# A change to a kernel

A Trainium2 kernel in Tile. Each change is traced through the code before it is run; then its result is given, and at the end why.

## The inputs

From the reference program:

~~~python
D_MODEL = 1024
BATCH = 1
SEQ = 256
DEPTH = 2
CHUNK = 64
Q_BLOCK = 128
N_A_LAYERS = (DEPTH + 1) // 2
N_B_LAYERS = DEPTH - N_A_LAYERS
A_HEADS = 16
A_HEAD_DIM = D_MODEL // A_HEADS
B_HEADS = 16
NOPE_DIM = 64
ROPE_DIM = 32
V_DIM = 64
Q_RANK = 768
KV_RANK = 256
ROPE_THETA = 10000.0
N_EXPERTS = 16
N_GROUPS = 4
EXPERTS_PER_GROUP = N_EXPERTS // N_GROUPS
GROUP_SCORE_TOP = 2
TOP_K = 2
D_EXPERT = 512
EPS = 1e-6
kernel_name = "fox_mla_yoco_grouped_moe_adaln"
_drawn_inputs = setup_inputs
def setup_inputs(seed: int = 0) -> dict:
    key = jax.random.key(seed)
    ks = iter(jax.random.split(key, 40))
    f32 = jnp.float32
    D = D_MODEL
    def w(shape, fan_in, gain=1.0):
        return gain * fan_in ** -0.5 * jax.random.normal(next(ks), shape, f32)
    def gain(shape):
        return 1.0 + 0.05 * jax.random.normal(next(ks), shape, f32)
    def small(shape, s):
        return s * jax.random.normal(next(ks), shape, f32)
    x = jax.random.normal(next(ks), (BATCH, SEQ, D), f32)
    c = jax.random.normal(next(ks), (BATCH, D), f32)
    offset = jax.random.randint(next(ks), (BATCH, 1), 0, 4096, dtype=jnp.int32)
    positions = (jnp.arange(SEQ, dtype=jnp.int32)[None, :] + offset).astype(jnp.int32)
    return {
        "x": x,
        "c": c,
        "positions": positions,
        "a_norm_g": gain((N_A_LAYERS, D)),
        "a_w_in": w((N_A_LAYERS, D, 3 * D + A_HEADS), D),
        "a_b_f": jax.random.uniform(next(ks), (N_A_LAYERS, A_HEADS), f32, 1.0, 5.0),
        "a_w_o": w((N_A_LAYERS, D, D), D),
        "kv_norm_g": gain((D,)),
        "kv_w_mod": w((D, 2 * D), D, 0.5),
        "kv_b_mod": small((2 * D,), 0.02),
        "kv_w_down": w((D, KV_RANK + ROPE_DIM), D),
        "kv_latent_g": gain((KV_RANK,)),
        "kv_w_up": w((KV_RANK, B_HEADS * (NOPE_DIM + V_DIM)), KV_RANK),
        "b_norm_g": gain((N_B_LAYERS, D)),
        "b_w_dq": w((N_B_LAYERS, D, Q_RANK), D),
        "b_q_norm_g": gain((N_B_LAYERS, Q_RANK)),
        "b_w_uq": w((N_B_LAYERS, Q_RANK, B_HEADS * (NOPE_DIM + ROPE_DIM)), Q_RANK),
        "b_w_o": w((N_B_LAYERS, B_HEADS * V_DIM, D), B_HEADS * V_DIM),
        "w_mod": w((DEPTH, D, 6 * D), D, 0.5),
        "b_mod": small((DEPTH, 6 * D), 0.02),
        "ffn_norm_g": gain((DEPTH, D)),
        "router_w": w((D, N_EXPERTS), D),
        "router_bias": small((N_EXPERTS,), 0.01),
        "exp_w_gate": w((DEPTH, N_EXPERTS, D, D_EXPERT), D),
        "exp_w_up": w((DEPTH, N_EXPERTS, D, D_EXPERT), D),
        "exp_w_down": w((DEPTH, N_EXPERTS, D_EXPERT, D), D_EXPERT),
        "final_norm_g": gain((D,)),
    }
def setup_inputs(seed=0):
    import zlib
    import numpy as np
    out = dict(_drawn_inputs(seed))
    spreads = {}
    factors = {'kv_norm_g': 4.281,
     'kv_b_mod': 5.277,
     'kv_latent_g': 4.096,
     'b_norm_g': 8.0,
     'b_q_norm_g': 8.0}
    for name, (base, spread) in spreads.items():
        noise = np.random.default_rng([zlib.crc32(name.encode()), seed]).standard_normal(out[name].shape)
        drawn = base * np.exp(spread * noise) if base else spread * noise
        out[name] = __import__('jax').numpy.asarray(drawn.astype(out[name].dtype))
    for name, factor in factors.items():
        out[name] = (out[name] * factor).astype(out[name].dtype)
    return out
~~~

## The kernel

This version passes the check below. Parts that the changes do not touch are left out, as marked.

~~~python
import math
from contextlib import ExitStack
import numpy as np
import concourse.bass as bass
import concourse.tile as tile
from concourse import mybir
from concourse._compat import with_exitstack
import concourse._compat as _compat
def _warn_once_fixed(msg, *args, **kwargs):
    kwargs.pop("level", None)
    pass
_compat.warn_once_per_call_stack = _warn_once_fixed
_compat.log.warn_once_per_call_stack = _warn_once_fixed
try:
    import concourse.bass as _b
# ... lines 16 to 25 left out
D = 1024
S = 256
T = S // 128
H = 16
HD = 64
ROPE = 32
QR = 768
KVR = 256
E = 16
EG = 4
F = 512
EPS = 1e-6
# ... lines 38 to 45 stand in the diff
for _k, _w in _PACK:
    _AT[_k] = (_n, _n + _w)
    _n += _w
NPACK = _n
@with_exitstack
def trunk_kernel(ctx, tc, A, out):
    nc = tc.nc
    V, SC, PL, PE = nc.vector, nc.scalar, nc.gpsimd, nc.tensor
    cst = ctx.enter_context(tc.tile_pool(name="cst", bufs=1))
    big = ctx.enter_context(tc.tile_pool(name="big", bufs=1))
    wk = ctx.enter_context(tc.tile_pool(name="wk", bufs=2))
    sm = ctx.enter_context(tc.tile_pool(name="sm", bufs=4))
    wp = ctx.enter_context(tc.tile_pool(name="wp", bufs=NB))
    psp = ctx.enter_context(tc.tile_pool(name="psp", bufs=1, space=bass.MemoryType.PSUM))
# ... lines 60 to 67 stand in the diff
    def moe_items(l):
        items = []
        for i in range(E // 2):
            for nm in ("g", "u"):
                w = A["exp_w_gate" if nm == "g" else "exp_w_up"]
                for c in range(2):
                    for e in range(2):
                        r = w[l, 2 * i + e].rearrange("(p k) n -> p k n", k=8)
                        items.append(((nm, l, i, c, e), r[:, 4 * c:4 * c + 4, :]))
            for c in range(2):
                for e in range(2):
# ... lines 79 to 84 stand in the diff
            plan(*it)
            while n < min(len(side), int((i + 1) * per + 1e-6)):
                plan(*side[n])
                n += 1
        for it in side[n:]:
            plan(*it)
    W0, W1, KVM = A["w_mod"][0], A["w_mod"][1], A["kv_w_mod"]
    for it in mod_unit("sc1_0", W0, D) + mod_unit("sh1_0", W0, 0):
        plan(*it)
# ... lines 94 to 110 stand in the diff
    r = A["b_w_dq"][0].rearrange("(p k) n -> p k n", k=8)
    u = A["kv_w_up"].rearrange("(p k) (a n) -> p k a n", k=2, a=2)
    q = A["b_w_uq"][0].rearrange("(p k) n -> p k n", k=6)
    for j in range(4):
        plan(("dq", j), r[:, 2 * j:2 * j + 2, :])
    def kvu(g):
        return ("kvu", g), u[:, :, :, 256 * g:256 * g + 256]
    plan(*kvu(0))
    for j in range(3):
        plan(("uqr", j), q[:, 2 * j:2 * j + 2, D:D + 512])
    main = []
    for g in range(4):
# ... lines 123 to 171 stand in the diff
            _, name, j = key
            w = get(key)
            if j == 0:
                macc[name] = big.tile([128, D], F32, name="macc", bufs=2)
            acc = macc[name]
            for kk in range(2):
                k = 2 * j + kk
                if k == 0:
# ... lines 180 to 188 stand in the diff
    nc.sync.dma_start(pack, A["pack"])
    def pk(name):
        return pack[:, _AT[name][0]:_AT[name][1]]
    x = cst.tile([128, T, D], F32, name="x")
# ... lines 193 to 202 stand in the diff
    lgcol, qgcol, bf, rbias = pk("lg"), pk("qg"), pk("bf"), pk("rb")
    iop = cst.tile([128, 128], I32, name="iop")
    nc.gpsimd.iota(iop, pattern=[[1, 128]], base=0, channel_multiplier=-1)
    ident = cst.tile([128, 128], F32, name="ident")
    V.tensor_scalar(ident, iop, 0.0, None, op0=ALU.is_equal)
    ones = cst.tile([128, 256], F32, name="ones")
    V.memset(ones, 1.0)
    strictb = cst.tile([128, 128], BF16, name="strictb")
    V.tensor_scalar(strictb, iop, 0.0, None, op0=ALU.is_gt)
    onesb = cst.tile([128, 128], BF16, name="onesb")
    V.memset(onesb, 1.0)
# ... lines 214 to 230 left out
    V.tensor_scalar(fMB, pmh, 80.0, None, op0=ALU.is_equal)
# ... lines 232 to 234 left out
    V.tensor_scalar(fB, fA, -1.0, 1.0, op0=ALU.mult, op1=ALU.add)
# ... lines 236 to 240 left out
    SC.activation(cact, pk("ccol"), AF.Silu)
# ... lines 242 to 245 left out
    for i, f in enumerate(INV_FREQ):
        nc.gpsimd.memset(invf[:, i:i + 1], float(f))
    def rotary():
# ... lines 249 to 253 left out
        for _ in range(2):
            V.tensor_scalar(rn, ang, 1.0 / (2 * math.pi), 12582912.0, op0=ALU.mult, op1=ALU.add)
            V.tensor_scalar(rn, rn, 12582912.0, None, op0=ALU.subtract)
            for cpart in TWO_PI:
                V.scalar_tensor_tensor(ang, rn, -cpart, ang, op0=ALU.mult, op1=ALU.add)
# ... lines 259 to 261 left out
        V.tensor_tensor(cosT, cosT, cosT, op=ALU.mult)
        V.tensor_scalar(cosT, cosT, -2.0, 1.0, op0=ALU.mult, op1=ALU.add)
    finish_at = {}
    M = {}
    def fin_col(name, b, bias, gain=None):
        acc = macc.pop(name)
        r_ = cst.tile([128, 8], F32, name="c_" + name)
        ps = bank(b)
        for k in range(8):
            PE.matmul(ps[:, k:k + 1], acc[:, k::8], ones[:, 0:1], start=True, stop=True)
        V.tensor_tensor(r_, ps[:, 0:8], bias, op=ALU.add)
# ... lines 273 to 284 stand in the diff
            PE.matmul(ps, ones[:, 0:128], acc[:, 512 * h:512 * h + 512], start=True, stop=True)
            SC.activation(g_[:, 512 * h:512 * h + 512], ps, AF.Copy)
        M[name] = g_
    def fin_router(l, G, sh, b):
        rwG = wk.tile([128, 8, E], F32, name="rwG", bufs=1)
        V.tensor_tensor(rwG, rw, M[G][:, :, None].to_broadcast([128, 8, E]), op=ALU.mult)
        ps = bank(b)
        for k in range(8):
            PE.matmul(ps[:, 0:E], M[sh][:, k:k + 1].to_broadcast([128, 128]), rw[:, k, :], start=k == 0, stop=k == 7)
        zc = wk.tile([128, E], F32, name="zc", bufs=1)
        V.tensor_copy(zc, ps[:, 0:E])
        M["router", l] = (rwG, zc)
    def split(src, lo_eng):
        dims = src.shape[1:]
        n_ = 1
        for d_ in dims:
            n_ *= d_
        hi = big.tile([128, 512], F32R, name="wh", bufs=4)
        lo = big.tile([128, 512], F32R, name="wl", bufs=4)
        def view(t_):
            v_ = t_[:, :n_]
# ... lines 306 to 311 left out
        SC.activation(hi, src, AF.Copy)
        lo_eng.tensor_tensor(lo, src, hi.bitcast(F32), op=ALU.subtract)
# ... lines 314 to 318 left out
    def rstd(xn, t):
        ss = sm.tile([128, 2], F32, name="ss")
        rs = sm.tile([128, 1], F32, name="rs")
        for h in range(2):
            cs = slice(512 * h, 512 * h + 512)
            SC.activation(xn[:, t, cs], x[:, t, cs], AF.Square, accum_out=ss[:, h:h + 1])
        V.tensor_tensor(rs, ss[:, 0:1], ss[:, 1:2], op=ALU.add)
        V.tensor_scalar(rs, rs, 1.0 / D, EPS, op0=ALU.mult, op1=ALU.add)
        PL.tensor_tensor(rs, rs, mhalf[:, 0:1], op=ALU.pow)
        return rs
    def normalise():
        xn = big.tile([128, T, D], F32, name="xn", tag="o8")
        rs = [rstd(xn, t) for t in range(T)]
        for t in range(T):
            V.tensor_scalar(xn[:, t, :], x[:, t, :], rs[t], None, op0=ALU.mult)
        return xn, rs
    def turn(src, stride, nk, outs, banks):
        for kk in range(0, nk, 2):
            ps = bank(banks[(kk // 2) % len(banks)])
            for k in (kk, kk + 1):
                for t in range(T):
                    o = (k - kk) * 256 + t * 128
                    PE.transpose(ps[:, o:o + 128], src[:, t, k::stride], ident)
            psv = ps.rearrange("p (a b) -> p a b", a=2)
            for dst, G, sh, pair in outs:
                d_ = dst[kk // 2]
                if G is None:
                    if kk % 4:
                        V.tensor_copy(d_, psv)
                    else:
                        SC.activation(d_, psv, AF.Copy)
                    continue
                hf = wk.tile([128, 2, S], F32, name="hf", tag="t2", bufs=3) if pair else d_
                for i, k in enumerate((kk, kk + 1)):
                    if i:
                        V.tensor_scalar(hf[:, i], psv[:, i], G[:, k:k + 1],
                                        None if sh is None else sh[:, k:k + 1], op0=ALU.mult,
                                        **({} if sh is None else {"op1": ALU.add}))
                    elif sh is None:
                        SC.activation(hf[:, i], psv[:, i], AF.Copy, scale=G[:, k:k + 1])
                    else:
                        SC.activation(hf[:, i], psv[:, i], AF.Identity, scale=G[:, k:k + 1], bias=sh[:, k:k + 1])
                if pair:
                    SC.activation(d_[:, 0], hf, AF.Copy)
                    (PL if kk % 4 else V).tensor_tensor(d_[:, 1], hf, d_[:, 0].bitcast(F32), op=ALU.subtract)
    def parts(name, nk=8):
        t_ = big.tile([128, 2, nk, S], F32R, name=name, tag="h16")
        return t_, [t_[:, :, kk:kk + 2, :] for kk in range(0, nk, 2)]
    SL = (slice(0, 128), slice(128, 384))
    def att_scores(hl, qa, ka, mask, scale, b):
# ... lines 369 to 375 stand in the diff
            V.tensor_tensor_reduce(y[:, SL[i]], ps[:, SL[i]], mask[:, 128 - 128 * i:256], scale=1.0, scalar=-3.0e38,
                                   op0=ALU.add, op1=ALU.max, accum_out=m[:, i:i + 1])
        V.tensor_scalar(m, m, -scale, None, op0=ALU.mult)
        for i in range(2):
            SC.activation(y[:, SL[i]], y[:, SL[i]], AF.Exp, scale=scale, bias=m[:, i:i + 1],
                          accum_out=s_[:, i:i + 1])
        V.reciprocal(s_, s_)
        for i in range(2):
            V.tensor_scalar(y[:, SL[i]], y[:, SL[i]], s_[:, i:i + 1], None, op0=ALU.mult)
        return y
    def att_turn(h, y, b):
# ... lines 387 to 393 stand in the diff
            SC.activation(pT, ps[:, 0:384], AF.Copy)
        return pT
    def att_pv(pTs, v, dst, b):
        ps = bank(b)
        for pr in range(2):
            for e in range(2):
                hl = 2 * pr + e
                d_ = ps[64 * e:64 * e + 64, 256 * pr:256 * pr + 256]
                PE.matmul(d_, v[:, 0, 64 * hl:64 * hl + 64], pTs[hl][:, 0:256], start=True, stop=False)
            for e in range(2):
                hl = 2 * pr + e
                d_ = ps[64 * e:64 * e + 64, 256 * pr + 128:256 * pr + 256]
                PE.matmul(d_, v[:, 1, 64 * hl:64 * hl + 64], pTs[hl][:, 256:384], start=False, stop=True)
        SC.activation(dst, ps.rearrange("p (a b) -> p a b", a=2), AF.Copy)
    def attention(mask, scale, proj, name, gname):
        oT = big.tile([128, 8, S], F32, name="oT", tag="o8")
# ... lines 410 to 413 left out
        def turns():
            for hl in range(4):
                pTs[hl] = att_turn(hl, ys.pop(hl), 4 + hl % 2)
        def pv(g, b):
            att_pv([pTs.pop(hl) for hl in range(4)], qkv[g][2], oT[:, 2 * g:2 * g + 2, :], b)
# ... lines 419 to 426 left out
        ohl = big.tile([128, 2, 8, S], F32R, name="ohl", tag="h16")
        def osplit(a, b, eng):
            SC.activation(ohl[:, 0, a:b, :], oT[:, a:b, :], AF.Copy)
            eng.tensor_tensor(ohl[:, 1, a:b, :], oT[:, a:b, :], ohl[:, 0, a:b, :].bitcast(F32), op=ALU.subtract)
        for g in range(3):
            osplit(2 * g, 2 * g + 2, PL if g == 1 else V)
        pieces = [(t, half) for t in range(T) for half in range(2)]
        accs = {p_: bank(b) for p_, b in zip(pieces, (0, 7, 1, 6))}
        ws = {}
        for hp in range(8):
            if hp == 6:
# ... lines 438 to 443 stand in the diff
                    for t in range(T):
                        mm3(accs[t, half], [ohl[:, j, hp, 128 * t:128 * t + 128] for j in range(2)], ws[hp, half],
                            hp == 0, False)
            if hp < 6 and hp % 2:
                done((name, hp // 2))
        for t, half in pieces:
            for hp in (6, 7):
                mm3(accs[t, half], [ohl[:, j, hp, 128 * t:128 * t + 128] for j in range(2)], ws[hp, half],
                    False, hp == 7)
# ... lines 453 to 459 stand in the diff
        V.tensor_scalar(dst[0:64, 0:4:2, :], src[0:64], scale, None, op0=ALU.mult)
        SC.activation(dst[0:64, 1:4:2, :], src[64:128], AF.Copy, scale=scale)
    R = slice(64, 96)
    def new_qkv(keys=True):
        qa = big.tile([128, 4, S], F32, name="qa", bufs=2)
        ka = big.tile([128, 4, S], F32, name="ka", bufs=2) if keys else None
        v = big.tile([128, T, 256], F32, name="v", bufs=2)
        return qa, ka, v
    ring = {"n": 0}
# ... lines 469 to 475 stand in the diff
            for c in range(2):
                ps = bank(2 + 2 * t + c)
                for kk in range(4):
                    PE.transpose(ps[:, 128 * kk:128 * kk + 128], x[:, t, 4 * c + kk::8], ident)
                xT = big.tile([128, 4, 128], F32, name="xT", tag="wh", bufs=4)
                if c:
                    V.tensor_copy(xT, ps.rearrange("p (k q) -> p k q", k=4))
                else:
                    SC.activation(xT, ps.rearrange("p (k q) -> p k q", k=4), AF.Copy)
# ... lines 485 to 490 stand in the diff
            V.scalar_tensor_tensor(zz[:, t, :], z[t][:, 0:E], rs[t], zc, op0=ALU.mult, op1=ALU.add)
        sc = wk.tile([128, T, E], F32, name="rsc", bufs=1)
        SC.activation(sc, zz, AF.Sigmoid)
        xst = big.tile([128, 2, T, D], F32R, name="xs", tag="h16")
        xs = {(j, t): xst[:, j, t, :] for j in range(2) for t in range(T)}
        for t in range(T):
            SC.activation(xs[0, t], xn[:, t, :], AF.Copy)
            for h, eng in enumerate((PL, V if t else PL)):
                cs_ = slice(512 * h, 512 * h + 512)
                eng.tensor_tensor(xs[1, t][:, cs_], xn[:, t, cs_], xs[0, t][:, cs_].bitcast(F32), op=ALU.subtract)
        TG = T * 4
        sel = wk.tile([128, TG, EG], F32, name="rsel", bufs=1)
        V.tensor_tensor(sel.rearrange("p (t g) e -> p t (g e)", t=T), sc,
                        rbias[:, None, :].to_broadcast([128, T, E]), op=ALU.add)
# ... lines 505 to 508 left out
        V.tensor_tensor(ce, other, mine, op=ALU.is_equal)
        V.tensor_tensor(cm, other, mine, op=ALU.is_gt)
        V.tensor_tensor(ce, ce, U[:, None, :, :].to_broadcast([128, TG, EG, EG]), op=ALU.mult)
        V.tensor_tensor(cm, cm, ce, op=ALU.add)
        rank = wk.tile([128, TG, EG], F32, name="rrank", bufs=1)
        V.tensor_reduce(rank, cm, axis=AX.X, op=ALU.add)
        duo = wk.tile([128, TG, EG], F32, name="rduo", bufs=1)
        V.scalar_tensor_tensor(duo, rank, 2.0, sel, op0=ALU.is_lt, op1=ALU.mult)
        gs = wk.tile([128, T, 4], F32, name="rgs", bufs=1)
        g8 = gs.rearrange("p t g -> p (t g)")
        V.tensor_reduce(g8, duo, axis=AX.X, op=ALU.add)
        gm = wk.tile([128, T], F32, name="rgm", bufs=1)
        V.tensor_reduce(gm, gs, axis=AX.X, op=ALU.max)
        V.tensor_tensor(gs, gs, gm[:, :, None].to_broadcast([128, T, 4]), op=ALU.is_equal)
        V.tensor_tensor(gs, gs, first[:, None, :].to_broadcast([128, T, 4]), op=ALU.mult)
        V.tensor_reduce(gm, gs, axis=AX.X, op=ALU.max)
# ... lines 525 to 534 left out
        V.scalar_tensor_tensor(pos, pp[:, 0:32].rearrange("p (t e) -> p t e", t=T), 1.0, mask,
                               op0=ALU.add, op1=ALU.mult)
        P = [big.tile([128, E, CAP], F32R, name="P", tag="ka", bufs=2) for t in range(T)]
# ... lines 538 to 543 left out
        V.tensor_tensor(comb, sc, mask, op=ALU.mult)
        wsum = wk.tile([128, T], F32, name="rwsum", bufs=1)
        V.tensor_reduce(wsum, comb, axis=AX.X, op=ALU.add)
# ... lines 547 to 553 left out
        V.tensor_reduce(cmax, cnt, axis=AX.X, op=ALU.max)
# ... lines 555 to 558 left out
        cs = wk.tile([128, E // 2], F32, name="rcs", bufs=1)
        yh = big.tile([128, 2, D], F32R, name="yh", tag="o8")
        XG, PT = {}, {}
        def pair(t, i):
            return P[t][:, 2 * i:2 * i + 2, :].rearrange("p e s -> p (e s)")
        def fold(i, ps, k0):
            for kk in range(4):
                k = k0 + kk
                src = ps[:, 128 * kk:128 * kk + 128]
                if kk % 2:
                    V.tensor_scalar(XG[i][:, k, :], src, G[:, k:k + 1], sh[:, k:k + 1],
                                    op0=ALU.mult, op1=ALU.add)
                else:
                    SC.activation(XG[i][:, k, :], src, AF.Identity, scale=G[:, k:k + 1], bias=sh[:, k:k + 1])
        def gather_rows(i):
            rows = big.tile([128, D], F32, name="rows", tag="qa", bufs=2)
            XG[i] = big.tile([128, 8, 128], F32, name="XG", tag="qa", bufs=2)
            for half in range(2):
                cs_ = slice(512 * half, 512 * half + 512)
                ps = bank(4 + half)
                for n in range(4):
                    PE.matmul(ps, pair(n // 2, i), xs[n % 2, n // 2][:, cs_], start=n == 0, stop=n == 3)
                if half:
                    V.tensor_copy(rows[:, cs_], ps)
                else:
                    SC.activation(rows[:, cs_], ps, AF.Copy)
            for half in range(2):
                ps = bank(2 + half)
                for kk in range(4):
                    PE.transpose(ps[:, 128 * kk:128 * kk + 128], rows[:, 4 * half + kk::8], ident)
                fold(i, ps, 4 * half)
        def gather(i, half, b):
            ps = bank(b)
            if half == 0:
                XG[i] = big.tile([128, 8, 128], F32, name="XG", tag="qa", bufs=2)
            for kk in range(4):
                k = 4 * half + kk
# ... lines 596 to 601 left out
            fold(i, ps, 4 * half)
        def slots(i, b):
# ... lines 604 to 609 left out
            PT[i] = wk.tile([128, T, 128], F32R, name="PT")
            V.tensor_copy(PT[i], ps[:, 0:256].rearrange("p (t q) -> p t q", t=T))
            for e in range(2):
                V.tensor_copy(cs[64 * e:64 * e + 64, i:i + 1], ps[64 * e:64 * e + 64, 256 + e:257 + e])
# ... lines 614 to 625 left out
        acc = {}
        def scatter(i, halves=(0, 1)):
            for half in halves:
                for t in range(T):
                    if i == 0:
                        acc[t, half] = bank(2 * t + half)
                    for j in range(2):
                        PE.matmul(acc[t, half], PT[i][:, t, :], yh[:, j, 512 * half:512 * half + 512],
                                  start=i == 0 and j == 0, stop=i == E // 2 - 1 and j == 1)
        gather_rows(0)
        regs = None
        for i in range(E // 2):
            pg = wide("g", i, 4)
            sg = wk.tile([128, F], F32, name="sg", tag="t2", bufs=3)
# ... lines 640 to 646 stand in the diff
            a = wk.tile([128, F], F32, name="act", tag="t2", bufs=3)
            V.scalar_tensor_tensor(a, sg, cs[:, i:i + 1], pu, op0=ALU.mult, op1=ALU.mult)
            if i:
                scatter(i - 1)
            pa = bank(4)
            for k in range(4):
                PE.transpose(pa[:, 128 * k:128 * k + 128], a[:, k::4], ident)
            aT = wk.tile([128, 4, 128], F32, name="aT", tag="t2", bufs=3)
            pav = pa.rearrange("p (a b) -> p a b", a=4)
            SC.activation(aT[:, 0:2], pav[:, 0:2], AF.Copy)
            V.tensor_copy(aT[:, 2:4], pav[:, 2:4])
            if i < E // 2 - 1:
                gather(i + 1, 0, 5)
            for half in range(2):
                py = bank(6 + half)
                cs_ = slice(512 * half, 512 * half + 512)
                for e in range(2):
                    get(("d", l, i, half, e))
                for k in range(4):
                    for e in range(2):
                        PE.matmul(py[64 * e:64 * e + 64, :], aT[:, k, 64 * e:64 * e + 64],
                                  live["d", l, i, half, e][:, k, :], start=k == 0, stop=k == 3)
                for e in range(2):
                    done(("d", l, i, half, e))
                if half == 0 and i < E // 2 - 1:
# ... lines 672 to 678 stand in the diff
            scatter(E // 2 - 1, (half,))
            cs_ = slice(512 * half, 512 * half + 512)
            for t in range(T):
                V.tensor_tensor(x[:, t, cs_], x[:, t, cs_], acc[t, half], op=ALU.add)
        vmax = nc.values_load(cmaxi[0:1, 0:1], min_val=0, max_val=S)
        with tc.If(vmax > CAP):
            rest = wk.tile([128, T, E], F32, name="rrest", bufs=1)
            V.tensor_scalar(rest, pos, float(CAP), None, op0=ALU.is_gt)
            V.tensor_tensor(rest, rest, comb, op=ALU.mult)
            xr = big.tile([128, T, D], F32, name="xr", tag="o8")
            for t in range(T):
                V.tensor_tensor(xr[:, t, :], xs[0, t].bitcast(F32), xs[1, t].bitcast(F32), op=ALU.add)
            hT = [big.tile([128, 2, S], F32, name="hT", tag="wl", bufs=4) for _ in range(4)]
            turn(xr, 8, 8, [(hT, G, sh, False)], (0, 1, 2, 3))
            for e in range(E):
                ve = nc.values_load(cnti[0:1, e:e + 1], min_val=0, max_val=S)
                with tc.If(ve > CAP):
                    for t in range(T):
                        ps2 = {}
                        for nm, b in (("g", 0), ("u", 1)):
                            ps2[nm] = bank(b)
                            w = A["exp_w_gate" if nm == "g" else "exp_w_up"][l, e].rearrange("(p k) n -> p k n", k=8)
                            for c in range(4):
                                wt = big.tile([128, 2, F], F32, name="wt", tag="qa", bufs=2)
# ... lines 703 to 707 left out
                        sg = wk.tile([128, F], F32, name="sg", tag="t2", bufs=3)
                        SC.activation(sg, ps2["g"], AF.Silu)
                        a = wk.tile([128, F], F32, name="act", tag="t2", bufs=3)
# ... lines 711 to 713 left out
                            PE.transpose(pa[:, 128 * k:128 * k + 128], a[:, k::4], ident)
                        aT = wk.tile([128, 4, 128], F32, name="aT", tag="t2", bufs=3)
                        V.tensor_copy(aT, pa.rearrange("p (a b) -> p a b", a=4))
                        py = [bank(3), bank(4)]
                        w = A["exp_w_down"][l, e].rearrange("(p k) n -> p k n", k=4)
                        for k in range(4):
                            wt = big.tile([128, D], F32, name="wt", tag="qa", bufs=2)
                            nc.sync.dma_start(wt, w[:, k, :])
                            for half in range(2):
                                PE.matmul(py[half], aT[:, k, :], wt[:, 512 * half:512 * half + 512],
                                          start=k == 0, stop=k == 3)
# ... lines 725 to 737 stand in the diff
    fin_col("sc1_0", 6, bcol[0][:, 1, :], pk("ga"))
    fin_col("sh1_0", 6, bcol[0][:, 0, :])
    h2, h2p = parts("h2")
    turn(xn, 8, 8, [(h2p, M["sc1_0"], M["sh1_0"], True)], (0, 1, 2, 3))
    pf = bank(6)
    for c in range(2):
        wfs = split(get("wf")[:, 4 * c:4 * c + 4, :], V)
        for kk in range(4):
            k = 4 * c + kk
            mm3(pf[0:96, 0:256], [w_[:, kk, :] for w_ in wfs], [h2[:, j, k, :] for j in range(2)], k == 0, k == 7)
    done("wf")
    zf = wk.tile([128, S], F32, name="zf", bufs=1)
    ef = wk.tile([128, S], F32, name="ef", bufs=1)
    V.tensor_scalar(zf[R], pf[R, 0:256], bf[R], None, op0=ALU.add)
# ... lines 752 to 754 left out
    V.scalar_tensor_tensor(zf[R], zf[R], 0.0, ef[R], op0=ALU.min, op1=ALU.subtract)
    V.tensor_tensor_scan(ef[R], ones[R, 0:256], zf[R], 0.0, op0=ALU.mult, op1=ALU.add)
    def proj_a(g, part, qkv):
        if part == 0:
            qa, ka, v = new_qkv()
            V.tensor_scalar(qa[R, :, :], ef[R, None, :].to_broadcast([32, 4, S]), fA[R], fB[R],
                            op0=ALU.mult, op1=ALU.add)
            for hl in range(4):
                h = 4 * g + hl
                V.tensor_scalar(ka[R, hl, :], ef[R], fMA[R, h:h + 1], fMB[R, h:h + 1], op0=ALU.mult, op1=ALU.add)
            for j, dst, scl in ((0, qa, HD ** -0.5), (1, ka, 1.0)):
                ps = ring_bank()
                w = get(("in", g, j))
                for blk in range(2):
                    for c in range(2):
                        ws = split(w[:, 4 * c:4 * c + 4, 128 * blk:128 * blk + 128], PL)
# ... lines 771 to 777 left out
        ps = [ring_bank(), ring_bank()]
        w = get(("in", g, 2))
        for c in range(4):
            ws = split(w[:, 2 * c:2 * c + 2, :], PL)
            for kk in range(2):
                k = 2 * c + kk
                for t in range(T):
                    mm3(ps[t][:, 0:256], [h2[:, i, k, 128 * t:128 * t + 128] for i in range(2)],
                        [w_[:, kk, :] for w_ in ws], k == 0, k == 7)
        done(("in", g, 2))
# ... lines 788 to 801 stand in the diff
    def rms_small(srcs, n, dst):
        sq = sm.tile([128, len(srcs)], F32, name="sq")
        o = 0
        for i, s_ in enumerate(srcs):
            w_ = s_.shape[-1]
            SC.activation(dst[:, o:o + w_], s_, AF.Square, accum_out=sq[:, i:i + 1])
            o += w_
        for i in range(1, len(srcs)):
            V.tensor_tensor(sq[:, 0:1], sq[:, 0:1], sq[:, i:i + 1], op=ALU.add)
        V.tensor_scalar(sq[:, 0:1], sq[:, 0:1], 1.0 / n, EPS, op0=ALU.mult, op1=ALU.add)
        nc.gpsimd.tensor_tensor(sq[:, 0:1], sq[:, 0:1], mhalf[:, 0:1], op=ALU.pow)
        o = 0
        for s_ in srcs:
            w_ = s_.shape[-1]
            V.tensor_scalar(dst[:, o:o + w_], s_, sq[:, 0:1], None, op0=ALU.mult)
            o += w_
    ckv = wk.tile([128, T, KVR], F32, name="ckv", tag="t2", bufs=3)
# ... lines 819 to 821 left out
    for k in range(8):
        ws = split(get(("kvd", k // 4))[:, k % 4, :], PL if k % 2 else V)
# ... lines 824 to 836 left out
    V.tensor_tensor(krr[:, :, 16:32], krr[:, :, 16:32], tr[:, :, 1], op=ALU.add)
# ... lines 838 to 844 left out
    cq = big.tile([128, T, QR], F32, name="cq", tag="o8")
    pq = [(bank(0), bank(1)), (bank(2), bank(3))]
    for k in range(8):
        for j, n in ((0, 512), (1, 256)):
            ws = split(get(("dq", k // 2))[:, k % 2, 512 * j:512 * j + n], V if j == 0 and k % 2 else PL)
# ... lines 850 to 855 left out
    def kv_part(g):
        qa, ka, v = new_qkv(g < 2)
        if g < 2:
            kas.append(ka)
# ... lines 860 to 865 left out
        wn, wv = split(w[:, :, 0, :], PL), split(w[:, :, 1, :], PL)
# ... lines 867 to 885 left out
    qr = [big.tile([128, 512], F32, name="qr", tag="yb", bufs=2) for t in range(T)]
    pr_ = [bank(0), bank(1)]
    for j in range(3):
        for kk in range(2):
            k = 2 * j + kk
            ws = split(get(("uqr", j))[:, kk, :], PL if kk else V)
# ... lines 892 to 894 left out
    for t in range(T):
        src = pr_[t].rearrange("p (h a r) -> p h a r", h=H, a=2)
        dst = qr[t].rearrange("p (h a r) -> p h a r", h=H, a=2)
        tmp = wk.tile([128, 512], F32, name="qt", tag="t2", bufs=3).rearrange("p (h a r) -> p h a r", h=H, a=2)
        cb = cosT[:, t, None, None, :].to_broadcast([128, H, 2, 16])
        sb_ = sinT[:, t, None, None, :].to_broadcast([128, H, 2, 16])
        V.tensor_tensor(dst, src, cb, op=ALU.mult)
        V.tensor_tensor(tmp, src, sb_, op=ALU.mult)
        V.tensor_tensor(dst[:, :, 0], dst[:, :, 0], tmp[:, :, 1], op=ALU.subtract)
        V.tensor_tensor(dst[:, :, 1], dst[:, :, 1], tmp[:, :, 0], op=ALU.add)
    def proj_b(g, part, qkv):
# ... lines 906 to 918 left out
        ps = ring_bank()
        w = get(("uq", g))
        for blk in range(2):
            for c in range(2):
                ws = split(w[:, 3 * c:3 * c + 3, 128 * blk:128 * blk + 128], PL)
                for kk in range(3):
                    k = 3 * c + kk
                    mm3(ps[:, 256 * blk:256 * blk + 256], [w_[:, kk, :] for w_ in ws],
                        [cqT[:, i, k, :] for i in range(2)], k == 0, k == 5)
        done(("uq", g))
# ... lines 929 to 943 stand in the diff
    parts, rest = [], 2.0 * math.pi
    for _ in range(3):
        e = math.floor(math.log2(rest))
        q = 2.0 ** (e - 7)
        p = math.floor(rest / q) * q
        parts.append(p)
        rest -= p
    parts.append(float(np.float32(rest)))
    return parts
TWO_PI = _two_pi_parts()
_INS = ["x", "positions", "a_w_in", "a_w_o", "kv_w_mod", "kv_w_down", "kv_w_up", "b_w_dq", "b_w_uq", "b_w_o",
        "w_mod", "b_mod", "exp_w_gate", "exp_w_up", "exp_w_down", "final_norm_g"]
def kernel(**inputs):
    import concourse.bacc as _bacc
    from concourse.bass_utils import run_bass_kernel_spmd as _run
    inputs = {k: np.asarray(v) for k, v in inputs.items()}
    nc = _bacc.Bacc("TRN2", target_bir_lowering=False, num_devices=1)
    arrays, args = {}, {}
    def add(name, a):
        a = np.ascontiguousarray(a)
        arrays[f"in_{name}_dram"] = a
        args[name] = nc.dram_tensor(f"in_{name}_dram", a.shape, mybir.dt.from_np(a.dtype), kind="ExternalInput").ap()
# ... lines 966 to 968 left out
    def cols(v):
        return v.reshape(-1, 128, v.shape[-1] // 128).transpose(1, 0, 2).reshape(128, -1)
    wf = inputs["a_w_in"][0][:, 3 * D:].reshape(128, 8, H)
    bf = inputs["a_b_f"][0].reshape(H, 1)
    z = np.zeros((128, 1), np.float32)
    small = {
        "ccol": cols(inputs["c"]),
        "bcol0": cols(inputs["b_mod"][0].reshape(6, D)),
        "bcol1": cols(inputs["b_mod"][1].reshape(6, D)),
        "kvb": cols(inputs["kv_b_mod"].reshape(2, D)),
# ... lines 979 to 981 left out
        "gb": cols(inputs["b_norm_g"]),
# ... lines 983 to 989 left out
    for name in _INS:
# ... lines 991 to 995 left out
        add(name, a)
    add("pack", np.concatenate([small[k] for k, _ in _PACK], axis=1))
    add("w_f", np.concatenate([np.zeros((128, 8, 64), np.float32), wf, wf], axis=2).reshape(128, 8 * 96))
    out = nc.dram_tensor("out_0_dram", (1, S, D), F32, kind="ExternalOutput").ap()
# ... lines 1000 to 1003 left out
~~~

## The check

Each version is built for the chip and then run in the instruction-level simulator with its race detector on. The run must end, and the outputs must be finite and agree with the reference within bounds. A version can fail by a data race, a semaphore race, a deadlock, NaN or inf, wrong values, a read of memory that it has not written, or a refusal by the build. The simulator fills memory that was never written with NaN and refuses most reads of bytes that still belong to an earlier tile. Tile gives a tile its slot at its first write; tiles of one tag take their slots in the order in which the code first writes them, while other ready work may be reordered; a deadlock over slots is found when the kernel is built.

## Change 1, to the kernel above

~~~diff
--- before.py
+++ after.py
@@ -38,8 +38,7 @@
 CAP = 64
 NEG = -1.0e30
 NB = 10
-NEARLY = 16
-NMID = 12
+SPAT = (10, 11, 12, 13)
 _PACK = [("ccol", 8), ("bcol0", 48), ("bcol1", 48), ("kvb", 16), ("ga", 8), ("gf0", 8), ("gf1", 8), ("gb", 8),
          ("gkv", 8), ("lg", 2), ("qg", 6), ("bf", 1), ("rb", 16), ("rw", 128)]
 _AT, _n = {}, 0
@@ -60,8 +59,8 @@
     def bank(i):
         return psp.tile([128, 512], F32, name=f"b{i}", tag=f"b{i}")
     stream = []
-    def plan(name, src):
-        stream.append((name, src))
+    def plan(name, src, tags=None):
+        stream.append((name, src, tags))
     def mod_unit(name, w, c0):
         r = w.rearrange("(p k) n -> p k n", k=8)
         return [(("mod", name, j), r[:, 2 * j:2 * j + 2, c0:c0 + D]) for j in range(4)]
@@ -79,6 +78,19 @@
                     r = A["exp_w_down"][l, 2 * i + e].rearrange("(p k) n -> p k n", k=4)
                     items.append((("d", l, i, c, e), r[:, :, 512 * c:512 * c + 512]))
         return items
+    class Pieces:
+        def __init__(self, tiles):
+            self.tiles = tiles
+        def __getitem__(self, at):
+            return self.tiles[at[1]][at[0], at[2]]
+    SPARE = (("at",) * 4, ("at", "at", "v", "v"), ("wl",) * 4, ("wh",) * 4)
+    def plan_moe(l, side):
+        items = moe_items(l)
+        for i, it in enumerate(items):
+            if i == 8:
+                for s_ in side:
+                    plan(*s_)
+            plan(*it, SPARE[SPAT.index(i)] if i in SPAT else None)
     def weave(main, side, per):
         n = 0
         for i, it in enumerate(main):
@@ -94,17 +106,16 @@
     plan("wf", A["w_f"].rearrange("p (k n) -> p k n", k=8))
     win = A["a_w_in"][0].rearrange("(p k) n -> p k n", k=8)
     main = [(("in", g, j), win[:, :, j * D + 256 * g:j * D + 256 * g + 256]) for g in range(4) for j in range(3)]
-    side = (mod_unit("g1_0", W0, 2 * D) + mod_unit("sc2_0", W0, 4 * D) + mod_unit("sh2_0", W0, 3 * D)
-            + mod_unit("g2_0", W0, 5 * D) )
+    side = (mod_unit("g1_0", W0, 2 * D) + mod_unit("sc2_0", W0, 4 * D) + mod_unit("sh2_0", W0, 3 * D))
     weave(main, side, len(side) / len(main))
     wo = A["a_w_o"][0].rearrange("(k p) n -> p k n", p=128)
     for j in range(4):
         plan(("wo0", j), wo[:, 2 * j:2 * j + 2, :])
     side = (mod_unit("sc_kv", KVM, D) + mod_unit("sh_kv", KVM, 0)
             + mod_unit("sc1_1", W1, D) + mod_unit("sh1_1", W1, 0))
-    for it in side[:NEARLY]:
+    for it in side:
         plan(*it)
-    weave(moe_items(0), side[NEARLY:], max(1, 16 - NEARLY) / 88)
+    plan_moe(0, mod_unit("g2_0", W0, 5 * D))
     r = A["kv_w_down"].rearrange("(p k) n -> p k n", k=8)
     for j in range(2):
         plan(("kvd", j), r[:, 4 * j:4 * j + 4, :])
@@ -123,49 +134,72 @@
         main.append((("uq", g), q[:, :, 256 * g:256 * g + 256]))
         if g < 3:
             main.append(kvu(g + 1))
-    side = (mod_unit("g1_1", W1, 2 * D) + mod_unit("sc2_1", W1, 4 * D) + mod_unit("sh2_1", W1, 3 * D)
-            + mod_unit("g2_1", W1, 5 * D))
+    side = (mod_unit("g1_1", W1, 2 * D) + mod_unit("sc2_1", W1, 4 * D) + mod_unit("sh2_1", W1, 3 * D))
     wo = A["b_w_o"][0].rearrange("(k p) n -> p k n", p=128)
-    weave(main, side[:NMID], NMID / len(main))
+    weave(main, side, len(side) / len(main))
     for j in range(4):
         plan(("wo1", j), wo[:, 2 * j:2 * j + 2, :])
-    for it in side[NMID:]:
-        plan(*it)
-    for it in moe_items(1):
-        plan(*it)
+    plan_moe(1, mod_unit("g2_1", W1, 5 * D))
     live = {}
-    state = {"issued": 0, "used": 0}
+    state = {"issued": 0, "used": 0, "held": 0}
     macc = {}
-    def issue(n):
-        while state["issued"] < min(n, len(stream)):
-            name, src = stream[state["issued"]]
-            shp = src.shape[1:]
-            n_ = 1
-            for d_ in shp:
-                n_ *= d_
-            t = wp.tile([128, 2048], F32, name="w", tag="w")
-            v = t[:, :n_]
-            if len(shp) == 2:
-                v = v.rearrange("p (a b) -> p a b", a=shp[0])
+    spare = []
+    def issue():
+        while state["issued"] < len(stream):
+            name, src, tags = stream[state["issued"]]
+            if tags is None:
+                if state["held"] == NB:
+                    return
+                state["held"] += 1
+                n_ = math.prod(src.shape[1:])
+                t = wp.tile([128, 2048], F32, name="w", tag="w")
+                v = t[:, :n_]
+                if len(src.shape) == 3:
+                    v = v.rearrange("p (a b) -> p a b", a=src.shape[1])
+                    nc.sync.dma_start(v, src)
+                else:
+                    v = v.rearrange("p (a b c) -> p a b c", a=src.shape[1], b=src.shape[2])
+                    for a_ in range(src.shape[1]):
+                        nc.sync.dma_start(v[:, a_], src[:, a_])
+                live[name] = v
             else:
-                v = v.rearrange("p (a b c) -> p a b c", a=shp[0], b=shp[1])
-            if len(shp) == 3:
-                for a_ in range(shp[0]):
-                    nc.sync.dma_start(v[:, a_], src[:, a_])
-            else:
-                nc.sync.dma_start(v, src)
-            live[name] = v
+                if not spare or spare[0] != tags:
+                    return
+                spare.pop(0)
+                pool = {"at": (wk, 6), "v": (big, 2), "wl": (big, 4), "wh": (big, 4)}
+                tiles = [pool[g][0].tile([128, 512], F32, name="w4", tag=g, bufs=pool[g][1]) for g in tags]
+                for i, t in enumerate(tiles):
+                    nc.sync.dma_start(t, src[:, i, :])
+                live[name] = Pieces(tiles)
             state["issued"] += 1
+    def give(i):
+        spare.append(SPARE[i])
+        issue()
     def get(name):
-        while name not in live:
-            issue(state["issued"] + 1)
+        assert name in live, name
         return live[name]
+    def drop():
+        name, _, tags = stream[state["used"]]
+        del live[name]
+        state["used"] += 1
+        if tags is None:
+            state["held"] -= 1
+        issue()
     def done(name):
         assert stream[state["used"]][0] == name, (stream[state["used"]][0], name)
-        del live[name]
-        state["used"] += 1
-        issue(state["used"] + NB)
+        drop()
         mods()
+    brows = {"g1_0": (0, 2), "g2_0": (0, 5), "g1_1": (1, 2), "g2_1": (1, 5)}
+    rows = {}
+    def add_row(name, acc, j):
+        l, i = brows[name]
+        if j in (1, 2):
+            cs = slice(512 * (j - 1), 512 * j)
+            V.tensor_tensor(acc[0:1, cs], acc[0:1, cs], rows.pop(name), op=ALU.add)
+        if j in (0, 1):
+            row = wk.tile([1, 512], F32, name="brow", bufs=1)
+            nc.gpsimd.dma_start(row, A["b_mod"][l, i * D + 512 * j:i * D + 512 * j + 512].rearrange("(o n) -> o n", o=1))
+            rows[name] = row
     def mods():
         while state["used"] < len(stream) and stream[state["used"]][0][0] == "mod":
             key = stream[state["used"]][0]
@@ -180,9 +214,9 @@
                     V.tensor_scalar(acc, w[:, kk, :], cact[:, 0:1], None, op0=ALU.mult)
                 else:
                     V.scalar_tensor_tensor(acc, w[:, kk, :], cact[:, k:k + 1], acc, op0=ALU.mult, op1=ALU.add)
-            del live[key]
-            state["used"] += 1
-            issue(state["used"] + NB)
+            if name in brows:
+                add_row(name, acc, j)
+            drop()
             if j == 3 and name in finish_at:
                 finish_at.pop(name)()
     pack = cst.tile([128, NPACK], F32, name="pack")
@@ -193,10 +227,9 @@
     xin = A["x"][0].rearrange("(t p) d -> p t d", p=128)
     posi = cst.tile([128, T], I32, name="posi")
     nc.sync.dma_start(posi, A["positions"][0].rearrange("(t p) -> p t", p=128))
-    issue(2)
     for t in range(T):
         nc.scalar.dma_start(x[:, t, :], xin[:, t, :])
-    issue(NB)
+    issue()
     bcol = [pk(f"bcol{l}").rearrange("p (j k) -> p j k", k=8) for l in range(2)]
     kvb = pk("kvb").rearrange("p (j k) -> p j k", k=8)
     rw = pk("rw").rearrange("p (k n) -> p k n", k=8)
@@ -273,12 +306,8 @@
         if gain is not None:
             V.scalar_tensor_tensor(r_, r_, 1.0, gain, op0=ALU.add, op1=ALU.mult)
         M[name] = r_
-    def fin_bc(name, b, brow, tag):
+    def fin_bc(name, b, tag):
         acc = macc.pop(name)
-        for h in range(2):
-            row = wk.tile([1, 512], F32, name="brow", tag="t2", bufs=3)
-            nc.gpsimd.dma_start(row, brow[512 * h:512 * h + 512].rearrange("(o n) -> o n", o=1))
-            V.tensor_tensor(acc[0:1, 512 * h:512 * h + 512], acc[0:1, 512 * h:512 * h + 512], row, op=ALU.add)
         g_ = big.tile([128, D], F32, name=tag)
         for h in range(2):
             ps = bank(b)
@@ -369,7 +398,7 @@
         ps = bank(b)
         PE.matmul(ps[:, 0:128], qa[0:96, hl, 0:128], ka[0:96, hl, 0:128], start=True, stop=True)
         PE.matmul(ps[:, 128:384], qa[0:96, hl, 128:256], ka[0:96, hl, 0:256], start=True, stop=True)
-        y = wk.tile([128, 384], F32, name="yatt", bufs=4)
+        y = wk.tile([128, 384], F32, name="yatt", tag="at", bufs=6)
         m = sm.tile([128, 2], F32, name="matt")
         s_ = sm.tile([128, 2], F32, name="satt")
         for i in range(2):
@@ -387,7 +416,7 @@
         ps = bank(b)
         for j in range(3):
             PE.transpose(ps[:, 128 * j:128 * j + 128], y[:, 128 * j:128 * j + 128], ident)
-        pT = wk.tile([128, 384], F32, name="pT", bufs=4)
+        pT = wk.tile([128, 384], F32, name="pT", tag="at", bufs=6)
         if h % 4 == 3:
             V.tensor_copy(pT, ps[:, 0:384])
         else:
@@ -438,6 +467,8 @@
                 turns()
                 pv(3, 2)
                 osplit(6, 8, V)
+                give(0)
+                give(1)
             for half in range(2):
                 ws[hp, half] = split(get((name, hp // 2))[:, hp % 2, 512 * half:512 * half + 512], V if hp < 1 else PL)
                 if hp < 6:
@@ -453,7 +484,8 @@
             cs = slice(512 * half, 512 * half + 512)
             tmp = wk.tile([128, 512], F32, name="otmp", tag="t2", bufs=3)
             V.tensor_tensor(tmp, accs[t, half], M[gname][:, cs], op=ALU.mult)
-            V.tensor_tensor(x[:, t, cs], x[:, t, cs], tmp, op=ALU.add)
+            (V if t else PL).tensor_tensor(x[:, t, cs], x[:, t, cs], tmp, op=ALU.add)
+        give(2)
         done((name, 3))
     def head_rows(ps, dst, scale):
         src = ps.rearrange("p (a b) -> p a b", a=2)
@@ -469,7 +501,11 @@
     def ring_bank():
         ring["n"] += 1
         return bank((0, 1, 7)[ring["n"] % 3])
-    def moe(l, G, sh, g2):
+    def final_gain():
+        M["fg"] = big.tile([128, D], F32, name="fg", tag="g1")
+        src = A["final_norm_g"]
+        nc.gpsimd.dma_start(M["fg"], bass.AP(tensor=src.tensor, offset=src.offset, ap=[[0, 128], [1, D]]))
+    def moe(l, G, sh):
         rwG, zc = M["router", l]
         z = [bank(6), bank(7)]
         for t in range(T):
@@ -485,6 +521,7 @@
                 for kk in range(4):
                     PE.matmul(z[t][:, 0:E], xT[:, kk, :], rwG[:, 4 * c + kk, :],
                               start=c == 0 and kk == 0, stop=c == 1 and kk == 3)
+        give(3)
         xn, rs = normalise()
         zz = wk.tile([128, T, E], F32, name="rzz", bufs=1)
         for t in range(T):
@@ -640,7 +677,9 @@
             SC.activation(sg, pg, AF.Silu)
             if i == 0:
                 slots(0, 6)
-                if l == 0:
+                if l:
+                    final_gain()
+                else:
                     with tc.issue_after(late):
                         rotary()
             pu = wide("u", i, 5)
@@ -672,7 +711,7 @@
                     gather(i + 1, 1, 4)
                     slots(i + 1, 5)
                 yb = big.tile([128, 512], F32, name="yb", bufs=2)
-                V.tensor_tensor(yb, py, g2[:, cs_], op=ALU.mult)
+                V.tensor_tensor(yb, py, M[f"g2_{l}"][:, cs_], op=ALU.mult)
                 SC.activation(yh[:, 0, cs_], yb, AF.Copy)
                 V.tensor_tensor(yh[:, 1, cs_], yb, yh[:, 0, cs_].bitcast(F32), op=ALU.subtract)
         for half in range(2):
@@ -725,13 +764,15 @@
                         for half in range(2):
                             cs_ = slice(512 * half, 512 * half + 512)
                             yb = big.tile([128, 512], F32, name="yb", bufs=2)
-                            V.tensor_tensor(yb, py[half], g2[:, cs_], op=ALU.mult)
+                            V.tensor_tensor(yb, py[half], M[f"g2_{l}"][:, cs_], op=ALU.mult)
                             V.tensor_tensor(x[:, t, cs_], x[:, t, cs_], yb, op=ALU.add)
-    finish_at["g1_0"] = lambda: fin_bc("g1_0", 6, A["b_mod"][0, 2 * D:3 * D], "g1")
+    finish_at["g1_0"] = lambda: fin_bc("g1_0", 6, "g1")
     finish_at["sc2_0"] = lambda: fin_col("sc2_0", 6, bcol[0][:, 4, :], pk("gf0"))
     finish_at["sh2_0"] = lambda: (fin_col("sh2_0", 6, bcol[0][:, 3, :]), fin_router(0, "sc2_0", "sh2_0", 6))
-    finish_at["g2_0"] = lambda: fin_bc("g2_0", 6, A["b_mod"][0, 5 * D:6 * D], "g2")
+    finish_at["g2_0"] = lambda: fin_bc("g2_0", 6, "g2")
     finish_at["sc_kv"] = lambda: fin_col("sc_kv", 5, kvb[:, 1, :], pk("gkv"))
+    finish_at["sc1_1"] = lambda: fin_col("sc1_1", 5, bcol[1][:, 1, :], pk("gb"))
+    finish_at["sh1_1"] = lambda: fin_col("sh1_1", 5, bcol[1][:, 0, :])
     finish_at["sh_kv"] = lambda: fin_col("sh_kv", 5, kvb[:, 0, :])
     xn, _ = normalise()
     mods()
@@ -788,14 +829,12 @@
         for t in range(T):
             SC.activation(qkv[2][:, t, :], ps[t][:, 0:256], AF.Copy)
     attention(maskA, 1.0, proj_a, "wo0", "g1_0")
-    moe(0, M["sc2_0"], M["sh2_0"], M["g2_0"])
-    finish_at["g1_1"] = lambda: fin_bc("g1_1", 6, A["b_mod"][1, 2 * D:3 * D], "g1")
+    moe(0, M["sc2_0"], M["sh2_0"])
+    finish_at["g1_1"] = lambda: fin_bc("g1_1", 6, "g1")
     finish_at["sc2_1"] = lambda: fin_col("sc2_1", 6, bcol[1][:, 4, :], pk("gf1"))
     finish_at["sh2_1"] = lambda: (fin_col("sh2_1", 6, bcol[1][:, 3, :]), fin_router(1, "sc2_1", "sh2_1", 6))
-    finish_at["g2_1"] = lambda: fin_bc("g2_1", 6, A["b_mod"][1, 5 * D:6 * D], "g2")
+    finish_at["g2_1"] = lambda: fin_bc("g2_1", 6, "g2")
     xn, _ = normalise()
-    fin_col("sc1_1", 6, bcol[1][:, 1, :], pk("gb"))
-    fin_col("sh1_1", 6, bcol[1][:, 0, :])
     hk = [big.tile([128, 2, 2, S], F32R, name="hk", tag=("qa", "ka")[i % 2], bufs=2) for i in range(4)]
     h2, h2p = parts("h2")
     turn(xn, 8, 8, [(hk, M["sc_kv"], M["sh_kv"], True), (h2p, M["sc1_1"], M["sh1_1"], True)], (0, 1, 2, 3))
@@ -929,15 +968,12 @@
         head_rows(ps, qa, 1.0)
         return kvs[g]
     attention(maskB, (HD + ROPE) ** -0.5, proj_b, "wo1", "g1_1")
-    fg = big.tile([128, D], F32, name="fg", tag="g1")
-    src = A["final_norm_g"]
-    nc.gpsimd.dma_start(fg, bass.AP(tensor=src.tensor, offset=src.offset, ap=[[0, 128], [1, D]]))
-    moe(1, M["sc2_1"], M["sh2_1"], M["g2_1"])
+    moe(1, M["sc2_1"], M["sh2_1"])
     xn = big.tile([128, T, D], F32, name="xn", tag="o8")
     rs = [rstd(xn, t) for t in range(T)]
     ov = out[0].rearrange("(t p) d -> p t d", p=128)
     for t in range(T):
-        V.scalar_tensor_tensor(xn[:, t, :], x[:, t, :], rs[t], fg, op0=ALU.mult, op1=ALU.mult)
+        V.scalar_tensor_tensor(xn[:, t, :], x[:, t, :], rs[t], M["fg"], op0=ALU.mult, op1=ALU.mult)
         nc.sync.dma_start(ov[:, t, :], xn[:, t, :])
 INV_FREQ = [1.0 * 10000.0 ** (-i / 16.0) for i in range(16)]
 def _two_pi_parts():
~~~

### Trace

1. The diff in order:
- Constants: `NEARLY` and `NMID` go, `SPAT = (10, 11, 12, 13)` comes.
- `plan` records carry tags; `Pieces`, `SPARE` and `plan_moe` are new.
- The stream is reordered: g2 mods move from the attention phases to just before MoE item 8, and all 16 kv/sc1_1/sh1_1 mods go before MoE 0.
- `issue`, `get`, `done` are rewritten, `give` and `drop` are new; `held` counts `wp` tiles, and spare items use tags at, v, wl, wh.
- `add_row` is new with tag `brow` (bufs 1).
- The two-stage initial issue becomes one.
- `fin_bc` loses its bias rows.
- `yatt` and `pT` share tag `at`, 6 slots.
- Gives are added at hp 6, at the end of attention, and after the router transposes.
- Half of the residual adds go to `PL`.
- `final_gain` moves into `moe`; `g2` is read as `M[f"g2_{l}"]`.
- The sc1_1 and sh1_1 finishes move to `finish_at`, bank 5.

2. Are item numbers matched with their shapes? `moe_items` gives per pair four g, four u, four d. Items 8 to 11 are d of pair 0 in order (c0e0, c0e1, c1e0, c1e1). Items 10 and 11 are therefore d c=1, and 12 and 13 are g of pair 1, c=0. Each source is [128, 4, 512], so four tiles of [128, 512] hold it exactly, 2048 B per partition each. `Pieces.__getitem__` with `[:, k, :]` gives `tiles[k][:, :]`, which is what the d matmul asks. The body of `wide` is left out; the printed d reader has the indexing that fits, and nothing printed contradicts it for g.

3. `get` no longer issues on demand. Can its assertion fire? Layer 0 at hp = 6: wo0 pieces 0 to 2 are done, so held = 10 is wo0 3 plus nine mods. `give(0)` and `give(1)` append to `spare`, and `issue` returns because held equals NB. `give(2)` does the same. `done((name, 3))` then drops wo0 3, and `mods()` consumes 16 mods, each drop issuing one more. Afterwards held = 10: items 0 to 7 and the first two g2_0 mods.

4. In `moe`, `give(3)` comes before any item is consumed. The four g items of pair 0 are dropped: mods 2 and 3 and items 8 and 9 enter, and held is 10 again. The next stream entry has tags; `spare[0]` is `SPARE[0]`, equal, so it issues without touching `held`. Items 11, 12, 13 match `SPARE[1..3]` in turn. Item 14 waits for a drop of u. So items 10 and 11 are live before d c=1 asks, and 12 and 13 before pair 1. For a spare item, `drop` leaves `held` alone. In layer 1 `spare` starts empty, the same sequence recurs with wo1 3, items 0 to 7 and one mod held at hp 6, and the order is again 0, 1, 2, 3. Last trip: the stream ends and `issue` stops at `len(stream)`.

5. Who owns the spare slots when the DMAs write? Tag `at`: 4 + 2 = 6 pieces, exactly six slots; the final `turns()` and `pv(3, 2)` are earlier in the code. Tag `v`: two pieces of 2048 B in two slots of [128, 2, 256], whose last reader is `pv(3)`. Tag `wl`: four pieces, with the last split's `mm3` earlier. Tag `wh`: `xT` tiles are read by the router matmuls before `give(3)`. The later users (kvd splits, `hT` in the overflow branch, the next attention) come in code after the pair 0 and pair 1 readers. Each slot wait depends on earlier instructions, and none of those needs a DMA queued later on sync. No cycle appears.

6. Can six `at` slots starve attention? `turns` starts with four `yatt`; y0 ends with its transposes, before pT0 is first written, so the count stays at four, the same for pT1, and so on down to four pT. That fits six. The group loop is left out, so the overlap of the next group's scores with `pv` is not seen. If scores stand before `pv`, two y fit and the third needs a pT released by `pv`, whose operands do not depend on that y; other ready work may be reordered ahead. No certain cycle follows from printed lines.

7. Bias rows. For g1_0, j=0 builds acc and loads b_mod[2D : 2D+512]; j=1 adds it to columns 0:512, then loads the second half; j=2 adds that to 512:1024; j=3 only accumulates. `fin_bc` sums all partitions with `ones`, so the bias on partition 0 enters once. `rows.pop` precedes the next tile, so one `brow` slot suffices. For g2 the index is 5, as before.

8. Is `M["g2_0"]` written before its first read? The four mods lie after item 7, so the last u `done` in pair 0 runs them and `fin_bc`, before `py` is multiplied. The mods are held since step 4. `fin_bc` uses bank 6: `slots(0, 6)` is earlier and `py = bank(6)` later, while `pu` sits in bank 5. For layer 1, `finish_at["g2_1"]` is set before its mods are reached.

9. The sc1_1 and sh1_1 finishes run inside `done((name, 3))` with bank 5, while the output accumulators are 0, 7, 1, 6 and are already read. `macc` has two slots and each name is popped on finishing. Their readers come after `moe(0)`, under the same names.

10. `PL.tensor_tensor(x, x, tmp)` has three SBUF fp32 operands; the Trainium skill's PSUM page bars GpSimd from PSUM only, and `tmp` is SBUF. The PSUM read stays on `V`.

11. `fg` reuses tag `g1`. The last reader of `g1_1` is the attention tail, before `moe(1)`; the writer, `final_gain` at i = 0, precedes the output loop, and no other `g1` tile follows it.

12. Space: `yatt` plus `pT` took 8 x 1536 = 12288 B; `at` takes 6 x 2048 = 12288 B. `brow` adds 2048 B in `wk`. The Trainium skill's SBUF page leaves about 208 KiB usable. `wp` has 81920 B and the visible `big` tags about as much; several `wk` and `cst` tiles are left out, so the total cannot be closed. That is the remaining doubt.

13. Other shapes: `len(src.shape) == 3` matches the old `len(shp) == 2`, and only `kvu` takes the four-dimensional branch. The removed `issue(2)` changed only DMA order. No reader of `NEARLY`, `NMID` or the `g2` parameter remains in the printed lines.

14. No certain fault was found. The riskiest new access is the spare weight pieces written into attention slots; the give placement after `pv(3, 2)` and tag equality in `issue` close it. Residual risks are the 2 KiB growth and the unseen group loop against six slots. The forecast is a pass.

Verdict before the run: it passes the check (chance of passing: 77 in 100).

### Result

The version passed the check.

## Why change 1 passed

A near version deadlocked:

~~~text
DeadlockException: Deadlock detected!
Tile brow_2211 (needed by I-2212, InstDMACopy from kernel.py::201) is waiting for a slot of tag 'brow' (without tag= or offset=, a tile's tag is its name) of pool 'wk' (bufs=1); all of that tag's slots are held by brow_2204.
Tile macc_2201 (needed by I-2202, InstTensorScalarPtr from kernel.py::214) is waiting for a slot of tag 'macc' (without tag= or offset=, a tile's tag is its name) of pool 'big' (bufs=2); all of that tag's slots are held by macc_1892, macc_1909.
[cut]
~~~

From that version to this one:

~~~diff
--- before.py
+++ after.py
@@ -772,4 +772,6 @@
     finish_at["g2_0"] = lambda: fin_bc("g2_0", 6, "g2")
     finish_at["sc_kv"] = lambda: fin_col("sc_kv", 5, kvb[:, 1, :], pk("gkv"))
+    finish_at["sc1_1"] = lambda: fin_col("sc1_1", 5, bcol[1][:, 1, :], pk("gb"))
+    finish_at["sh1_1"] = lambda: fin_col("sh1_1", 5, bcol[1][:, 0, :])
     finish_at["sh_kv"] = lambda: fin_col("sh_kv", 5, kvb[:, 0, :])
     xn, _ = normalise()
@@ -834,6 +836,4 @@
     finish_at["g2_1"] = lambda: fin_bc("g2_1", 6, "g2")
     xn, _ = normalise()
-    fin_col("sc1_1", 6, bcol[1][:, 1, :], pk("gb"))
-    fin_col("sh1_1", 6, bcol[1][:, 0, :])
     hk = [big.tile([128, 2, 2, S], F32R, name="hk", tag=("qa", "ka")[i % 2], bufs=2) for i in range(4)]
     h2, h2p = parts("h2")
~~~

The easiest place to break was the two-slot ring `macc[name] = big.tile([128, D], F32, name="macc", bufs=2)`. This change moves the g2_0 mods before MoE item 8, and `moe` itself needs `M["g2_0"]`. The g2_0 accumulator must therefore get a slot inside `moe(0)`.

The lines `finish_at["sc1_1"]` and `finish_at["sh1_1"]` keep this right. Each `fin_col` pops and reads its accumulator as soon as mod j=3 is consumed, before `moe(0)`.

In the near version those two `fin_col` calls stood after `moe(0)`. Its message says `macc_2201` waits while `macc_1892` and `macc_1909` hold both slots. They are likely sc1_1 and sh1_1, with `macc_2201` likely g2_0. Their releasing reads are matmuls that write bank 6, which has one slot and takes its tiles in the order of the code; the `py = bank(6 + half)` tiles of `moe(0)` come first there and are freed only by the multiply with g2_0, so the wait is circular.

`brow_2211` is likely a consequence: `brow_2204` cannot be released until its add into the blocked accumulator runs.

The kernel before the change also finished sc1_1 and sh1_1 after `moe(0)`. There the g2_0 mods were woven into the first attention, and no mod was consumed during MoE 0. The deciding rule, that a full tag must free a slot before a new tile's first write, comes from the message.

On a chip. No chip run of this version is shown, and a pass in the simulator leaves that open.

The trace in hindsight. Step 9 decided it: "`macc` has two slots and each name is popped on finishing". It closed the risk without tracing g2_0 as the third claimant.

Step 1 has two false phrases. "all 16 kv/sc1_1/sh1_1 mods go before MoE 0" is listed as an alteration, but `NEARLY = 16` already put them there. "g2 mods move from the attention phases" is false for g2_1: with `NMID = 12` its four mods already followed the wo1 pieces.

The pass settles step 6's doubt about six `at` slots and step 12's space doubt for this build. Steps 2, 6 and 12 touched left-out lines: the body of `wide`, the group loop and several tiles.

To carry over. When deferred weight work is moved into a later phase, list every accumulator still unfinished there against the tag's `bufs`, and where they hold all of that tag's slots, check that a slot is freed by a releasing read that does not depend on the work that needs the new slot.
